# A change to a kernel

A Trainium2 kernel in Tile for eight cores. Each change is traced through the code before it is run; then its result is given, and at the end why.

## The reference

~~~python
import jax, jax.numpy as jnp
from jax import lax
import numpy as np
D_MODEL = 4096
BATCH = 1
SEQ = 256
DEPTH = 1
D_MIX = D_MODEL
W_LRU = D_MIX // 2
W_ATT = D_MIX - W_LRU
LRU_BLOCKS = 16
LRU_BW = W_LRU // LRU_BLOCKS
CONV_W = 4
C_RG = 8.0
N_HEADS = 16
HEAD_DIM = W_ATT // N_HEADS
GRID_W = 64
WIN_R = 8
WIN_C = 16
EPS = 1e-6
D_IN = 2 * W_LRU + 4 * W_ATT
kernel_name = "hybrid_rglru_natten_parallel_heads"
def rms_norm(x, g):
    x32 = x.astype(jnp.float32)
    y = x32 * lax.rsqrt(jnp.mean(x32 * x32, axis=-1, keepdims=True) + EPS)
    return (y * g.astype(jnp.float32)).astype(x.dtype)
def _lin_combine(left, right):
    a_l, b_l = left
    a_r, b_r = right
    return a_l * a_r, a_r * b_l + b_r
def rglru_bidir(xa, conv_w, conv_b, wa, ba, wx, bx, lam):
    B, S, W = xa.shape
    xp = jnp.pad(xa, ((0, 0), (CONV_W // 2, CONV_W - 1 - CONV_W // 2), (0, 0)))
    xc = sum(xp[:, j:j + S] * conv_w[j] for j in range(CONV_W)) + conv_b
    xb = xc.reshape(B, S, LRU_BLOCKS, LRU_BW)
    r = jax.nn.sigmoid((jnp.einsum('bsnk,enkj->ebsnj', xb, wa).reshape(2, B, S, W)
                        + ba[:, None, None]).astype(jnp.float32))
    i = jax.nn.sigmoid((jnp.einsum('bsnk,enkj->ebsnj', xb, wx).reshape(2, B, S, W)
                        + bx[:, None, None]).astype(jnp.float32))
    log_a = -C_RG * r * jax.nn.softplus(-lam.astype(jnp.float32))[:, None, None]
    a = jnp.exp(log_a)
    b = jnp.sqrt(-jnp.expm1(2.0 * log_a)) * (i * xc.astype(jnp.float32)[None])
    _, h_f = lax.associative_scan(_lin_combine, (a[0], b[0]), axis=1)
    _, h_b = lax.associative_scan(_lin_combine, (a[1], b[1]), axis=1, reverse=True)
    return (h_f + h_b).astype(xa.dtype)
def neighbourhood_attention(q, k, v, rpb):
    B, S, H, Dh = q.shape
    rows = S // GRID_W
    kr = min(WIN_R, rows)
    kc = WIN_C
    scale = Dh ** -0.5
    qg = q.reshape(B, rows, GRID_W, H, Dh)
    kg = k.reshape(B, rows, GRID_W, H, Dh)
    vg = v.reshape(B, rows, GRID_W, H, Dh)
    col = jnp.arange(GRID_W)
    c_start = jnp.clip(col - kc // 2, 0, GRID_W - kc)
    col_idx = c_start[:, None] + jnp.arange(kc)
    col_off = col_idx - col[:, None] + (WIN_C - 1)
    def row_block(args):
        r, q_row = args
        r_start = jnp.clip(r - kr // 2, 0, rows - kr)
        row_idx = r_start + jnp.arange(kr)
        ridx = row_idx[:, None, None]
        cidx = col_idx[None]
        kb = kg[:, ridx, cidx]
        vb = vg[:, ridx, cidx]
        row_off = row_idx - r + (WIN_R - 1)
        bias = rpb[:, row_off[:, None, None], col_off[None]]
        bias = jnp.transpose(bias, (0, 2, 1, 3)).astype(jnp.float32)
        s = jnp.einsum('bchd,bkcwhd->bhckw', q_row, kb).astype(jnp.float32) * scale + bias
        p = jax.nn.softmax(s.reshape(B, H, GRID_W, kr * kc), axis=-1)
        p = p.reshape(B, H, GRID_W, kr, kc).astype(v.dtype)
        return jnp.einsum('bhckw,bkcwhd->bchd', p, vb)
    out = lax.map(row_block, (jnp.arange(rows), jnp.moveaxis(qg, 1, 0)))
    return jnp.moveaxis(out, 0, 1).reshape(B, S, H * Dh)
def hybrid_layer(x, cond, norm_g, w_ada, b_ada, w_in, conv_w, conv_b, lru_wa, lru_ba,
                 lru_wx, lru_bx, lru_lambda, rpb, gn_lru, gn_att, w_out):
    B, S, D = x.shape
    mod = cond @ w_ada + b_ada
    shift, scl, gate = jnp.split(mod, 3, axis=-1)
    h = rms_norm(x, norm_g) * (1.0 + scl[:, None]) + shift[:, None]
    p = h @ w_in
    cuts = [W_LRU, 2 * W_LRU, 2 * W_LRU + W_ATT, 2 * W_LRU + 2 * W_ATT, 2 * W_LRU + 3 * W_ATT]
    xa, ga, q, k, v, gb = jnp.split(p, cuts, axis=-1)
    ya = rglru_bidir(xa, conv_w, conv_b, lru_wa, lru_ba, lru_wx, lru_bx, lru_lambda)
    ya = rms_norm(ya, gn_lru) * jax.nn.silu(ga)
    yb = neighbourhood_attention(q.reshape(B, S, N_HEADS, HEAD_DIM),
                                 k.reshape(B, S, N_HEADS, HEAD_DIM),
                                 v.reshape(B, S, N_HEADS, HEAD_DIM), rpb)
    yb = rms_norm(yb, gn_att) * jax.nn.silu(gb)
    y = jnp.concatenate([ya, yb], axis=-1) @ w_out
    return x + gate[:, None] * y
def setup_float32(seed: int = 0) -> dict:
    key = jax.random.key(0)
    ks = jax.random.split(key, 20)
    nrm = jax.random.normal
    f32 = jnp.float32
    u = jax.random.uniform(ks[12], (DEPTH, 2, W_LRU), f32, 0.9, 0.999)
    a0 = u ** (1.0 / C_RG)
    return {
        "x": nrm(ks[0], (BATCH, SEQ, D_MODEL), f32),
        "c": nrm(ks[1], (BATCH, D_MODEL), f32),
        "norm_g": 1.0 + 0.01 * nrm(ks[2], (DEPTH, D_MODEL), f32),
        "w_ada": nrm(ks[3], (DEPTH, D_MODEL, 3 * D_MODEL), f32) * (0.5 * D_MODEL ** -0.5),
        "b_ada": 0.01 * nrm(ks[4], (DEPTH, 3 * D_MODEL), f32),
        "w_in": nrm(ks[5], (DEPTH, D_MODEL, D_IN), f32) * D_MODEL ** -0.5,
        "conv_w": nrm(ks[6], (DEPTH, CONV_W, W_LRU), f32) * CONV_W ** -0.5,
        "conv_b": 0.01 * nrm(ks[7], (DEPTH, W_LRU), f32),
        "lru_wa": nrm(ks[8], (DEPTH, 2, LRU_BLOCKS, LRU_BW, LRU_BW), f32) * LRU_BW ** -0.5,
        "lru_ba": 0.01 * nrm(ks[9], (DEPTH, 2, W_LRU), f32),
        "lru_wx": nrm(ks[10], (DEPTH, 2, LRU_BLOCKS, LRU_BW, LRU_BW), f32) * LRU_BW ** -0.5,
        "lru_bx": 0.01 * nrm(ks[11], (DEPTH, 2, W_LRU), f32),
        "lru_lambda": jnp.log(a0) - jnp.log1p(-a0),
        "rpb": 0.1 * nrm(ks[13], (DEPTH, N_HEADS, 2 * WIN_R - 1, 2 * WIN_C - 1), f32),
        "gn_lru": 1.0 + 0.01 * nrm(ks[14], (DEPTH, W_LRU), f32),
        "gn_att": 1.0 + 0.01 * nrm(ks[15], (DEPTH, W_ATT), f32),
        "w_out": nrm(ks[16], (DEPTH, D_MIX, D_MODEL), f32) * D_MIX ** -0.5,
        "final_g": 1.0 + 0.01 * nrm(ks[17], (D_MODEL,), f32),
    }
def reference_float32(x, c, norm_g, w_ada, b_ada, w_in, conv_w, conv_b, lru_wa, lru_ba, lru_wx,
              lru_bx, lru_lambda, rpb, gn_lru, gn_att, w_out, final_g):
    cond = jax.nn.silu(c)
    for l in range(DEPTH):
        x = hybrid_layer(x, cond, norm_g[l], w_ada[l], b_ada[l], w_in[l], conv_w[l], conv_b[l],
                         lru_wa[l], lru_ba[l], lru_wx[l], lru_bx[l], lru_lambda[l], rpb[l],
                         gn_lru[l], gn_att[l], w_out[l])
    return rms_norm(x, final_g)
_drawn_inputs = setup_float32
def setup_float32(seed=0):
    import zlib
    import numpy as np
    out = dict(_drawn_inputs(seed))
    spreads = {}
    factors = {'norm_g': 8.0,
     'b_ada': 6.088,
     'conv_b': 8.0,
     'lru_wa': 3.927,
     'lru_ba': 64.0,
     'lru_bx': 64.0,
     'rpb': 7.263,
     'gn_lru': 62.898,
     'gn_att': 62.475,
     'final_g': 31.851}
    for name, (base, spread) in spreads.items():
        noise = np.random.default_rng([zlib.crc32(name.encode()), seed]).standard_normal(out[name].shape)
        drawn = base * np.exp(spread * noise) if base else spread * noise
        out[name] = __import__('jax').numpy.asarray(drawn.astype(out[name].dtype))
    for name, factor in factors.items():
        out[name] = (out[name] * factor).astype(out[name].dtype)
    return out
def setup_inputs():
    return {k: jnp.asarray(v).astype(jnp.bfloat16) for k, v in setup_float32(0).items()}
def reference(**inputs):
    out = reference_float32(**{k: v.astype(jnp.float32) for k, v in inputs.items()})
    return jax.tree.map(lambda v: v.astype(jnp.bfloat16), out)
~~~

## The kernel

This version passes the check below.

~~~python
import contextlib
import numpy as np
import ml_dtypes
import concourse.tile as tile
import concourse.bass as bass
from concourse import mybir
from concourse.replica_groups import get_dma_mask_from_physical, logical_to_physical_core_id
BF = mybir.dt.bfloat16
F32 = mybir.dt.float32
AF = mybir.ActivationFunctionType
ALU = mybir.AluOpType
AX = mybir.AxisListType
CORES = ("core_a", "core_b", "hbm")
GROUPS = [list(range(8))]
NEG = -1e30
EPS = 1e-6
def input_shard_spec():
    return {
        "conv_w": (None, None, CORES),
        "conv_b": (None, CORES),
        "lru_wa": (None, None, CORES, None, None),
        "lru_ba": (None, None, CORES),
        "lru_wx": (None, None, CORES, None, None),
        "lru_bx": (None, None, CORES),
        "lru_lambda": (None, None, CORES),
        "rpb": (None, CORES, None, None),
        "gn_lru": (None, CORES),
        "gn_att": (None, CORES),
        "w_out": (None, None, CORES),
        "final_g": (CORES,),
    }
def _tables():
    ident = np.eye(128, dtype=np.float32)
    mask = np.zeros((128, 64), np.float32)
    for p in range(128):
        c = 63 - p % 64
        s = min(max(c - 8, 0), 48)
        row = np.full(64, NEG, np.float32)
        row[s:s + 16] = 0.0
        mask[p] = row
    return np.concatenate([ident, mask], axis=1).astype(ml_dtypes.bfloat16)
def kernel(tc, ins, outs):
    nc = tc.nc
    st = contextlib.ExitStack()
    with st:
        sb = st.enter_context(tc.sbuf_pool(name="sb", bufs=1))
        wp = st.enter_context(tc.sbuf_pool(name="wp", bufs=10))
        ps = st.enter_context(tc.psum_pool(name="ps", bufs=1))
        dr = st.enter_context(tc.tile_pool(name="dr", bufs=1, space=bass.MemoryType.DRAM))
        st.enter_context(tc.manual_schedule())
        _body(tc, nc, ins, outs, sb, wp, ps, dr)
def _body(tc, nc, ins, outs, sb, wp, ps, dr):
    x = ins["x"][0]
    w_in = ins["w_in"][0].rearrange("(k p) c -> p k c", p=128)
    w_ada = ins["w_ada"][0].rearrange("(d p) c -> p d c", p=128)
    w_out = ins["w_out"][0].rearrange("(k p) c -> p k c", p=128)
    out = outs[0][0]
    SYNC = mybir.DependencyInfo(mybir.DependencyClass.Sync, mybir.DependencyReason.DATA)
    table = nc.inline_tensor(_tables(), name="const_table")
    COL0 = {"xa": 0, "ga": 2048, "q": 4096, "k": 6144, "v": 8192, "gb": 10240}
    SECS = ("xa", "q", "k", "v", "ga", "gb")
    big = []
    def load(out_ap, in_ap, kib):
        d = nc.sync.dma_start(out=out_ap, in_=in_ap)
        ahead = 0
        for prev, size in reversed(big):
            ahead += size
            if ahead >= 1000:
                tc.add_manual_dep(d.ins, prev.ins.name, SYNC, reason="throttle")
                break
        big.append((d, kib))
        return d
    def wtile(name):
        return wp.tile([128, 4112], BF, name=name, tag="w")[:, 0:4096]
    xt = [sb.tile([128, 4112], BF, name=f"xt{t}", tag="b8", bufs=3) for t in range(2)]
    stA = sb.tile([128, 128], BF, name="stA")
    stB = sb.tile([64, 128], BF, name="stB")
    tabs = sb.tile([128, 192], BF, name="tabs")
    load(xt[0][:, 0:2048], x[0:128, 0:2048], 0)
    load(xt[0][:, 2048:4096], x[0:128, 2048:4096], 0)
    nc.scalar.dma_start(out=tabs[:], in_=table[:, :])
    nc.scalar.dma_start(out=stA[96:128, :], in_=ins["c"][0].rearrange("(r q) -> r q", q=128))
    nc.scalar.dma_start(out=stA[64:96, :], in_=ins["norm_g"][0].rearrange("(r q) -> r q", q=128))
    nc.scalar.dma_start(out=stA[0:64, :], in_=ins["b_ada"][0, 0:8192].rearrange("(r q) -> r q", q=128))
    load(xt[1][:, 0:2048], x[128:256, 0:2048], 256)
    load(xt[1][:, 2048:4096], x[128:256, 2048:4096], 256)
    pid = nc.sync.partition_id()
    pid_a = nc.scalar.partition_id()
    pid_g = nc.gpsimd.partition_id()
    wa_t, win_t = {}, {}
    def load_ada(c):
        for s in (1, 0):
            w = wtile("wa").rearrange("p (d e) -> p d e", d=4)
            for d in range(4):
                load(w[:, d:d + 1], w_ada[:, bass.ds(pid * 4 + d, 1), s * 4096 + c * 1024:s * 4096 + (c + 1) * 1024], 256)
            wa_t[c, s] = w
    def load_quarter(c, names):
        w = wtile("wq").rearrange("p (s k e) -> p s k e", s=2, k=8)
        for i, s in enumerate(names):
            for k in range(0, 8, 4):
                load(w[:, i, k:k + 4], w_in[:, c * 8 + k:c * 8 + k + 4, bass.ds(pid * 256 + COL0[s], 256)], 256)
            for k in range(8):
                win_t[s, c * 8 + k] = w[:, i, k, :]
    halves = {}
    def load_half(s, ks=range(0, 16, 4)):
        if s not in halves:
            halves[s] = wtile("wh").rearrange("p (k e) -> p k e", k=16)
        w = halves[s]
        for k in ks:
            load(w[:, k:k + 4], w_in[:, 16 + k:20 + k, bass.ds(pid * 256 + COL0[s], 256)], 256)
        for k in range(16):
            win_t[s, 16 + k] = w[:, k, :]
    nc.vector.memset(stB[:], 0.0)
    ones = sb.tile([128, 128], BF, name="ones")
    nc.vector.memset(ones[:], 1.0)
    half = sb.tile([128, 2], F32, name="half")
    junk = sb.tile([128, 1], F32, name="junk")
    nc.vector.memset(half[:], -0.5)
    epsc = sb.tile([128, 1], F32, name="epsc")
    nc.vector.memset(epsc[:], EPS)
    rp = sb.tile([14, 128], BF, name="rp")
    nc.vector.memset(rp[:], 0.0)
    xpad = sb.tile([128, 2, 259], F32, name="xpad")
    nc.vector.memset(xpad[:], 0.0)
    rows = {}
    pos = [0]
    def srow(name, ap, n, eng=nc.gpsimd):
        rows[name] = pos[0]
        eng.dma_start(out=stB[pos[0]:pos[0] + n, :], in_=ap)
        pos[0] += n
    srow("bgt", ins["b_ada"][0, bass.ds(pid_g * 512 + 8192, 512)].rearrange("(r q) -> r q", q=128), 4)
    srow("fg", ins["final_g"][:].rearrange("(r q) -> r q", q=128), 4)
    srow("cw", ins["conv_w"][0].rearrange("t (n q) -> (t n) q", q=128), 8)
    srow("cb", ins["conv_b"][0].rearrange("(n q) -> n q", q=128), 2)
    srow("ba", ins["lru_ba"][0].rearrange("e (n q) -> (e n) q", q=128), 4)
    srow("bx", ins["lru_bx"][0].rearrange("e (n q) -> (e n) q", q=128), 4)
    srow("lam", ins["lru_lambda"][0].rearrange("e (n q) -> (e n) q", q=128), 4)
    ident = tabs[:, 0:128]
    maskneg = tabs[0:64, 128:192]
    flip = sb.tile([64, 192], BF, name="flip")
    nc.vector.memset(flip[:], 0.0)
    nc.vector.tensor_copy(flip[:, 64:128], tabs[0:64, 63::-1])
    load_ada(0)
    load_quarter(0, ("xa", "q"))
    nc.sync.dma_start(out=rp[0:7, 48:79], in_=ins["rpb"][0, 0, 4:11, :])
    nc.sync.dma_start(out=rp[7:14, 48:79], in_=ins["rpb"][0, 1, 4:11, :])
    load_ada(1)
    rpd = dr.tile([14, 128], BF, name="rpd")
    nc.sync.dma_start(out=rpd[:], in_=rp[:])
    srow("gl", ins["gn_lru"][0].rearrange("(n q) -> n q", q=128), 2, nc.sync)
    srow("ga", ins["gn_att"][0].rearrange("(n q) -> n q", q=128), 2, nc.sync)
    load_quarter(0, ("k", "v"))
    load_quarter(0, ("ga", "gb"))
    lw = {}
    hm = [sb.tile([64, 7, 64], BF, name=f"hm{h}") for h in range(2)]
    rpa = rpd[:]
    def bank(tag, shape, name, dtype=F32):
        return ps.tile(shape, dtype, name=name, tag=tag, bufs=1)
    xT = sb.tile([128, 32, 256], F32, name="xT", tag="t32")
    hT = sb.tile([128, 32, 256], BF, name="hT")
    hflat = hT[:].rearrange("p k t -> p (k t)")
    ssx = sb.tile([128, 2, 2], F32, name="ssx")
    rsx = sb.tile([128, 2], F32, name="rsx")
    dgx = sb.tile([128, 2, 2, 128], BF, name="dgx")
    xres = sb.tile([128, 2, 512], BF, name="xres")
    def xstat(t):
        nc.scalar.activation(hflat[:, t * 4096:t * 4096 + 2048], xt[t][:, 0:2048], AF.Square, accum_out=ssx[:, t, 0:1])
        nc.vector.scalar_tensor_tensor(hflat[:, t * 4096 + 2048:(t + 1) * 4096], xt[t][:, 2048:4096], 1.0, xt[t][:, 2048:4096], ALU.mult, ALU.mult, accum_out=ssx[:, t, 1:2])
        r1 = rsx[:, t:t + 1]
        nc.vector.tensor_add(r1, ssx[:, t, 0:1], ssx[:, t, 1:2])
        nc.vector.tensor_scalar(r1, r1, 1.0 / 4096, EPS, ALU.mult, ALU.add)
        nc.gpsimd.tensor_tensor(r1, r1, half[:, 0:1], ALU.pow)
    def xdiag(t):
        r1 = rsx[:, t:t + 1]
        nc.vector.tensor_scalar(dgx[:, t, 0, :], ident, r1, None, ALU.mult)
        nc.vector.scalar_tensor_tensor(dgx[:, t, 1, :], ident, r1, dgx[:, t, 0, :], ALU.mult, ALU.subtract)
    xstat(0)
    xdiag(0)
    xstat(1)
    def keep_warm(n):
        wup = bank("tp", [128, 128], "wup")
        for i in range(n):
            nc.tensor.matmul(wup[:], lhsT=ones[:], rhs=ones[:], start=True, stop=True)
    keep_warm(64)
    colA = bank("gv", [128, 128], "colA", BF)
    nc.tensor.transpose(colA[:], stA[:], ident)
    condb = sb.tile([128, 32], BF, name="condb")
    nc.scalar.activation(condb[:], colA[:, 96:128], AF.Silu)
    condm = sb.tile([128, 4], BF, name="condm")
    nc.scalar.copy(condm[:], condb[:, bass.ds(pid_a * 4, 4)])
    gcol = sb.tile([128, 32], F32, name="gcol")
    nc.vector.tensor_copy(gcol[:], colA[:, 64:96])
    bmod = sb.tile([128, 4, 16], F32, name="bmod")
    nc.vector.tensor_scalar(bmod[:, :, 0:8], colA[:, 32:64].rearrange("p (c k) -> p c k", c=4), 1.0, 0.125, ALU.add, ALU.mult)
    nc.vector.tensor_scalar(bmod[:, :, 8:16], colA[:, 0:32].rearrange("p (c k) -> p c k", c=4), 0.125, None, ALU.mult)
    def xtrans(t, g):
        tp = bank("a_" + SECS[g % 6], [128, 4, 128], "tpx")
        for i in range(4):
            xs = xt[t][:, (g * 4 + i) * 128:(g * 4 + i + 1) * 128]
            nc.tensor.matmul(tp[:, i, :], lhsT=xs, rhs=dgx[:, t, 0, :], start=True, stop=False)
            nc.tensor.matmul(tp[:, i, :], lhsT=xs, rhs=dgx[:, t, 1, :], start=False, stop=True)
        if g % 2 == 0:
            nc.scalar.copy(xT[:, g * 4:(g + 1) * 4, t * 128:(t + 1) * 128], tp[:])
        else:
            nc.vector.tensor_copy(xT[:, g * 4:(g + 1) * 4, t * 128:(t + 1) * 128], tp[:])
    def gemv(gv, c, s):
        for d in range(4):
            for j in range(8):
                o = (1 - s) * 8 + j
                nc.tensor.matmul(gv[:, o:o + 1], lhsT=wa_t[c, s][:, d, j * 128:(j + 1) * 128], rhs=condm[:, d:d + 1],
                                 start=(s == 1 and d == 0 and j == 0), stop=(s == 0 and d == 3 and j == 7), skip_group_check=True)
    incs = {}
    mas = [sb.tile([128, 8, 16], F32, name=f"ma{c}") for c in range(4)]
    mst = contextlib.ExitStack()
    mcc = mst.enter_context(tc.collective(replica_groups=GROUPS, shared_outs=[m[:] for m in mas], sems=4))
    def mod_send(c, gv):
        part = sb.tile([128, 16], F32, name=f"part{c}")
        nc.vector.tensor_add(part[:], gv[:], bmod[:, c, :])
        incs[c] = mcc.remote_dma_broadcast_einops(mas[c][:], part[:], remote_sem=mcc.sems[c], repeat="R p f -> S p R f")
    def modulate(c):
        red = sb.tile([128, 16], F32, name=f"red{c}")
        mcc.wait_inc(mcc.sems[c], incs[c], acquire=[mas[c][:]])
        nc.vector.tensor_reduce(red[:], mas[c][:].rearrange("p r f -> p f r"), AX.X, ALU.add)
        nc.vector.tensor_mul(red[:, 0:8], red[:, 0:8], gcol[:, c * 8:(c + 1) * 8])
        for j in range(8):
            kt = c * 8 + j
            if j % 3 == 2 or j == 7:
                nc.scalar.activation(hT[:, kt, :], xT[:, kt, :], AF.Identity, scale=red[:, j:j + 1], bias=red[:, 8 + j:9 + j])
            else:
                nc.vector.tensor_scalar(hT[:, kt, :], xT[:, kt, :], red[:, j:j + 1], red[:, 8 + j:9 + j], ALU.mult, ALU.add)
    for g in range(4):
        xtrans(0, g)
    xdiag(1)
    for g in range(4, 8):
        xtrans(0, g)
    gv = bank("gv", [128, 16], "gv")
    for g in range(2):
        xtrans(1, g)
    gemv(gv, 0, 1)
    xtrans(1, 2)
    gemv(gv, 0, 0)
    mod_send(0, gv)
    for g in range(3, 8):
        xtrans(1, g)
    for t in range(2):
        nc.scalar.copy(xres[:, t, :], xt[t][:, bass.ds(pid_a * 512, 512)])
    accs = {}
    def section(s, ks):
        if s not in accs:
            accs[s] = bank("a_" + s, [128, 2, 256], "acc_" + s)
        for kt in ks:
            for i in range(2):
                wt = win_t[s, kt]
                a = accs[s][:, i, :]
                fl = dict(start=(kt == 0 and i == 0), stop=(kt == 31), skip_group_check=True)
                if s == "v":
                    nc.tensor.matmul(a, lhsT=hT[:, kt, i * 128:(i + 1) * 128], rhs=wt, **fl)
                else:
                    nc.tensor.matmul(a, lhsT=wt[:, i * 128:(i + 1) * 128], rhs=hT[:, kt, :], **fl)
    load_quarter(1, ("xa", "q"))
    load_ada(2)
    load_quarter(1, ("k", "v"))
    load_half("xa", (0, 4))
    load_ada(3)
    load_quarter(1, ("ga", "gb"))
    load_half("xa", (8, 12))
    for nm in ("lru_wa", "lru_wx"):
        w = sb.tile([128, 4, 128], BF, name=nm)
        load(w[:], ins[nm][0].rearrange("e n k j -> k (e n) j"), 240)
        lw[nm] = w
    def load_bias(h):
        hsrc = bass.AP(tensor=rpa.tensor, offset=rpa.offset + h * 7 * 128, ap=[[1, 64], [128, 7], [1, 64]])
        load(hm[h][:], hsrc, 105)
    load_half("q")
    for i in range(4):
        load_half("k", (4 * i,))
        if i % 2 == 0:
            load_bias(i // 2)
    load_half("ga")
    for s in ("v", "gb"):
        load_half(s)
    def gemv_send(c):
        gv = bank("gv", [128, 16], "gv")
        gemv(gv, c, 1)
        gemv(gv, c, 0)
        mod_send(c, gv)
    keep_warm(8)
    modulate(0)
    section("xa", range(0, 8))
    section("q", range(0, 8))
    gemv_send(1)
    for s in ("k", "v", "ga"):
        section(s, range(0, 8))
    section("gb", range(0, 8))
    modulate(1)
    section("xa", range(8, 16))
    colB = bank("tp", [128, 64], "colB", BF)
    nc.tensor.transpose(colB[:], stB[:], ident[0:64, 0:64])
    cols = sb.tile([128, 64], F32, name="cols")
    nc.vector.tensor_copy(cols[:], colB[:])
    def col(name, i=0, n=1):
        return cols[:, rows[name] + i:rows[name] + i + n]
    sp = sb.tile([128, 4], F32, name="sp")
    sp2 = sb.tile([128, 4], F32, name="sp2")
    nc.scalar.activation(sp[:], col("lam", 0, 4), AF.Abs)
    nc.scalar.activation(sp[:], sp[:], AF.Exp, scale=-1.0)
    nc.scalar.activation(sp[:], sp[:], AF.Ln, bias=1.0)
    nc.vector.tensor_scalar(sp2[:], col("lam", 0, 4), -1.0, 0.0, ALU.mult, ALU.max)
    nc.vector.tensor_add(sp[:], sp[:], sp2[:])
    m4 = sb.tile([128, 4], F32, name="m4")
    p2 = sb.tile([128, 4], F32, name="p2")
    nc.vector.tensor_scalar(m4[:], sp[:], -4.0, None, ALU.mult)
    nc.vector.tensor_scalar(p2[:], sp[:], 2.0, None, ALU.mult)
    bh = sb.tile([128, 8], F32, name="bh")
    nc.vector.tensor_scalar(bh[:], cols[:, rows["ba"]:rows["ba"] + 8], 0.5, None, ALU.mult)
    dgf = sb.tile([128, 4, 128], BF, name="dgf", tag="dg")
    for j in range(4):
        nc.vector.tensor_scalar(dgf[:, j, :], ident, col("fg", j), None, ALU.mult)
    section("q", range(8, 16))
    gemv_send(2)
    for s in ("k", "v"):
        section(s, range(8, 16))
    fgp = bank("tp", [128, 512], "fgp")
    nc.tensor.matmul(fgp[:], lhsT=ones[:], rhs=dgf[:].rearrange("p a b -> p (a b)"), start=True, stop=True)
    fgb = sb.tile([128, 512], BF, name="fgb")
    nc.vector.tensor_copy(fgb[:], fgp[:])
    modulate(2)
    section("xa", range(16, 24))
    gemv_send(3)
    section("ga", range(8, 16))
    section("gb", range(8, 16))
    modulate(3)
    mst.close()
    section("xa", range(24, 32))
    xc = sb.tile([128, 2, 256], F32, name="xc")
    xb = sb.tile([128, 2, 256], BF, name="xb")
    for n in range(2):
        nc.scalar.copy(xpad[:, n, 2:258], accs["xa"][:, n, :])
    for n in range(2):
        nc.vector.tensor_scalar(xc[:, n, :], xpad[:, n, 0:256], col("cw", n), col("cb", n), ALU.mult, ALU.add)
        for tap in range(1, 4):
            nc.vector.scalar_tensor_tensor(xc[:, n, :], xpad[:, n, tap:tap + 256], col("cw", tap * 2 + n), xc[:, n, :], ALU.mult, ALU.add)
        nc.vector.tensor_copy(xb[:, n, :], xc[:, n, :])
    section("q", range(16, 28))
    QS = 128.0 ** -0.5
    qT = sb.tile([128, 2, 2, 256], BF, name="qT")
    kT = sb.tile([128, 2, 2, 256], BF, name="kT")
    lt = sb.tile([128, 2, 4, 2, 256], F32, name="lt", tag="t32")
    def gates(n):
        thr, thi, av, tv = (lt[:, n, i] for i in range(4))
        for gi, (nm, dst, tag) in enumerate((("lru_wa", thr, "a_xa"), ("lru_wx", thi, "tp"))):
            gp = bank(tag, [128, 2, 256], "gp")
            for e in range(2):
                nc.tensor.matmul(gp[:, e, :], lhsT=lw[nm][:, e * 2 + n, :], rhs=xb[:, n, :], start=True, stop=True)
            for e in range(2):
                b = gi * 4 + e * 2 + n
                nc.scalar.activation(dst[:, e, :], gp[:, e, :], AF.Tanh, scale=0.5, bias=bh[:, b:b + 1])
        for e in range(2):
            k = e * 2 + n
            nc.scalar.activation(tv[:, e, :], thr[:, e, :], AF.Tanh, scale=p2[:, k:k + 1], bias=p2[:, k:k + 1])
        for e in range(2):
            k = e * 2 + n
            nc.scalar.activation(av[:, e, :], thr[:, e, :], AF.Exp, scale=m4[:, k:k + 1], bias=m4[:, k:k + 1])
        nc.vector.scalar_tensor_tensor(thi, thi, 1.0, xc[:, n:n + 1, :].to_broadcast([128, 2, 256]), ALU.add, ALU.mult)
    hh = sb.tile([128, 2, 2, 256], F32, name="hh")
    def lru_pre(n, eng):
        thr, thi, av, tv = (lt[:, n, i] for i in range(4))
        if eng is nc.vector:
            eng.scalar_tensor_tensor(thi, av, 1.0, thi, ALU.add, ALU.mult)
        else:
            eng.tensor_scalar(thr, av, 1.0, None, ALU.add)
            eng.tensor_tensor(thi, thi, thr, ALU.mult)
    def lru_post(n, eng):
        thr, thi, av, tv = (lt[:, n, i] for i in range(4))
        eng.tensor_tensor(tv, tv, thi, ALU.mult)
    def scans(n):
        thr, thi, av, tv = (lt[:, n, i] for i in range(4))
        nc.vector.tensor_tensor_scan(hh[:, 0, n, :], av[:, 0, :], tv[:, 0, :], 0.0, ALU.mult, ALU.add)
        nc.vector.tensor_tensor_scan(hh[:, 1, n, ::-1], av[:, 1, ::-1], tv[:, 1, ::-1], 0.0, ALU.mult, ALU.add)
    gates(0)
    section("q", range(28, 32))
    section("k", range(16, 18))
    gates(1)
    nc.vector.tensor_scalar(qT[:, 0], accs["q"][:], QS, None, ALU.mult)
    nc.vector.scalar_tensor_tensor(qT[:, 1], accs["q"][:], QS, qT[:, 0], ALU.mult, ALU.subtract)
    lru_pre(1, nc.gpsimd)
    lru_pre(0, nc.vector)
    for n in range(2):
        nc.scalar.activation(lt[:, n, 3], lt[:, n, 3], AF.Sqrt)
    section("k", range(18, 32))
    for h in range(2):
        nc.vector.tensor_add(hm[h][:], hm[h][:], maskneg[:, None, :].to_broadcast([64, 7, 64]))
    nc.vector.tensor_copy(kT[:, 0], accs["k"][:])
    nc.vector.tensor_sub(kT[:, 1], accs["k"][:], kT[:, 0])
    lru_post(1, nc.gpsimd)
    lru_post(0, nc.vector)
    scans(0)
    nc.vector.tensor_add(hh[:, 0, 0], hh[:, 0, 0], hh[:, 1, 0])
    ya = hh[:, 0]
    def silu2(nm):
        th = sb.tile([128, 2, 256], BF, name="th" + nm)
        sg = sb.tile([128, 2, 256], BF, name="sg" + nm)
        nc.scalar.activation(th[:], accs[nm][:], AF.Tanh, scale=0.5)
        nc.vector.scalar_tensor_tensor(sg[:], th[:], 1.0, accs[nm][:], ALU.add, ALU.mult)
        return sg
    stp = {}
    def stats(s, nm):
        s2 = sb.tile([128, 2, 256], BF, name="s2" + nm)
        nc.scalar.activation(s2[:], s, AF.Square)
        stp[nm] = bank("gv", [128, 2], "st" + nm)
        for t in range(2):
            for n in range(2):
                nc.tensor.matmul(stp[nm][:, t:t + 1], lhsT=s2[:, n, t * 128:(t + 1) * 128], rhs=ones[:, 0:1], start=(n == 0), stop=(n == 1))
    section("ga", range(16, 32))
    scans(1)
    nc.vector.tensor_add(hh[:, 0, 1], hh[:, 0, 1], hh[:, 1, 1])
    sg_a = silu2("ga")
    section("v", range(16, 32))
    stats(ya, "a")
    ally = {}
    def exchange(nm, y, g, sg, st):
        pay = sb.tile([128, 514], BF, name="pay" + nm)
        for n in range(2):
            nc.vector.scalar_tensor_tensor(pay[:, n * 256:(n + 1) * 256], y[:, n, :], col(g, n), sg[:, n, :], ALU.mult, ALU.mult)
        nc.vector.tensor_copy(pay[:, 512:514], stp[st][:])
        al = sb.tile([128, 8, 514], BF, name="all" + nm, tag="b8", bufs=3)
        with tc.collective(replica_groups=GROUPS, shared_outs=[al[:]], sems=1) as cc:
            inc = cc.remote_dma_broadcast_einops(al[:], pay[:], remote_sem=cc.sems[0], repeat="R p f -> S p R f")
            cc.wait_inc(cc.sems[0], inc, acquire=[al[:]])
        ally[nm] = al
    exchange("ga", ya, "gl", sg_a, "a")
    vv = sb.tile([128, 2, 256], BF, name="vv")
    nc.scalar.copy(vv[:], accs["v"][:])
    wo, gtw = [], []
    for q in range(4):
        w = wtile("wo").rearrange("p (k e) -> p k e", k=8)
        for a in range(0, 8, 2):
            load(w[:, a:a + 2, :], w_out[:, q * 8 + a:q * 8 + a + 2, :], 256)
        wo.append(w)
    for hf in range(2):
        for q in range(2):
            w = wtile("wg").rearrange("p (k e) -> p k e", k=16)
            for a, b in ((0, 4), (4, 8), (8, 12), (12, 16)) if (hf, q) != (1, 1) else ((0, 4), (4, 8), (8, 12), (12, 14), (14, 16)):
                load(w[:, a:b, :], w_ada[:, q * 16 + a:q * 16 + b, bass.ds(pid * 512 + 8192 + hf * 256, 256)], (b - a) * 64)
            gtw.append(w)
    za = [wp.tile([128, 4112], BF, name=f"za{t}", tag="w").rearrange("p (r c) -> p r c", r=8) for t in range(2)]
    nc.gpsimd.memset(za[0], 1.0)
    P = sb.tile([128, 4, 256], BF, name="P")
    mx = sb.tile([128, 4], F32, name="mx")
    sm = sb.tile([128, 4], F32, name="sm")
    Ss = []
    for h in range(2):
        S = bank(("a_q", "a_k")[h], [128, 2, 256], "S")
        for t in range(2):
            for rr in range(2):
                m0 = 3 - rr - 2 * t
                nc.tensor.matmul(S[:, t, :], lhsT=flip[:, 64 - rr * 64:192 - rr * 64], rhs=hm[h][:, m0:m0 + 4, :].rearrange("p a b -> p (a b)"),
                                 start=(t == 0 and rr == 0), stop=False, skip_group_check=True)
        for t in range(2):
            ts_ = slice(t * 128, (t + 1) * 128)
            for i, (a, b) in enumerate(((0, 0), (1, 0), (0, 1))):
                nc.tensor.matmul(S[:, t, :], lhsT=qT[:, a, h, ts_], rhs=kT[:, b, h, :], start=False, stop=(i == 2), skip_group_check=True)
        Ss.append(S)
    for h in range(2):
        nc.vector.tensor_reduce(mx[:, 2 * h:2 * h + 2], Ss[h][:], AX.X, ALU.max, negate=True)
    for h in range(2):
        for t in range(2):
            i = 2 * h + t
            nc.scalar.activation(P[:, i, :], Ss[h][:, t, :], AF.Exp, bias=mx[:, i:i + 1], accum_out=sm[:, i:i + 1])
    nc.vector.reciprocal(sm[:], sm[:])
    for i in range(4):
        nc.vector.tensor_scalar(P[:, i, :], P[:, i, :], sm[:, i:i + 1], None, ALU.mult)
    section("gb", range(16, 30))
    PT = sb.tile([128, 2, 2, 256], BF, name="PT")
    pt = bank("tp", [128, 2, 2, 256], "pt", BF)
    for h in range(2):
        for kt in range(2):
            for t in range(2):
                nc.tensor.transpose(pt[:, h, kt, t * 128:(t + 1) * 128], P[:, 2 * h + t, kt * 128:(kt + 1) * 128], ident)
    nc.vector.tensor_copy(PT[:], pt[:])
    section("gb", range(30, 32))
    gate_b = silu2("gb")
    def oproj(o, hf, nm, t, ks=range(16)):
        al = ally[nm]
        for kk in ks:
            r, n = kk // 2, kk % 2
            nc.tensor.matmul(o[:], lhsT=al[:, r, n * 256 + t * 128:n * 256 + (t + 1) * 128], rhs=wo[hf * 2 + kk // 8][:, kk % 8, :], start=(kk == 0), stop=(kk == 15))
    def token_scale(hf, nm, f):
        ss = sb.tile([128, 2], F32, name=f"ss{hf}")
        nc.vector.tensor_reduce(ss[:], ally[nm][:, :, 512:514].rearrange("p r t -> p t r"), AX.X, ALU.add)
        nc.vector.tensor_scalar(ss[:], ss[:], (0.25 if hf == 0 else 1.0) / 2048, EPS, ALU.mult, ALU.add)
        nc.gpsimd.tensor_tensor(ss[:], ss[:], half[:], ALU.pow)
        nc.vector.tensor_scalar(ss[:], ss[:], f, None, ALU.mult)
        return ss
    def gate_gemv(hf, ks):
        for d in ks:
            for j in range(2):
                nc.tensor.matmul(gvg[:, hf * 2 + j:hf * 2 + j + 1], lhsT=gtw[hf * 2 + d // 16][:, d % 16, j * 128:(j + 1) * 128], rhs=condb[:, d:d + 1],
                                 start=False, stop=(hf == 1 and d == 23 and j == 1), skip_group_check=True)
    gbp = [None, None]
    def gate_rows(hf, ks):
        for d in ks:
            if d == 24:
                gbp[hf] = bank("a_gb", [128, 256], "gbp1")
            nc.tensor.matmul(gbp[hf][:], lhsT=condrep[:, d - 24, :], rhs=gtw[hf * 2 + d // 16][:, d % 16, :], start=(d == 24), stop=(d == 31), skip_group_check=True)
    dgts = {}
    def gate_diag(hf):
        gt = sb.tile([128, 2], F32, name=f"gt{hf}")
        nc.vector.tensor_copy(gt[:], gvg[:, hf * 2:hf * 2 + 2])
        dgts[hf] = sb.tile([128, 2, 128], BF, name=f"dgt{hf}")
        for j in range(2):
            nc.vector.tensor_scalar(dgts[hf][:, j, :], ident, gt[:, j:j + 1], None, ALU.mult)
    def gate_spread(hf):
        if hf == 0:
            gbp[hf] = bank("a_ga", [128, 256], "gbp0")
        nc.tensor.matmul(gbp[hf][:], lhsT=ones[:], rhs=dgts[hf][:].rearrange("p a b -> p (a b)"), start=(hf == 0), stop=(hf == 0), skip_group_check=True)
    zvs = {}
    def zmul(hf, t):
        cs = slice(hf * 256, (hf + 1) * 256)
        zvs[hf, t] = sb.tile([128, 256], BF, name=f"zv{hf}{t}")
        nc.vector.tensor_mul(zvs[hf, t][:], u[t][:, cs], gbp[hf][:])
    def zrest(hf, t):
        cs = slice(hf * 256, (hf + 1) * 256)
        zv = zvs[hf, t]
        zj = sb.tile([128, 256], BF, name=f"zj{hf}{t}")
        nc.vector.tensor_add(zv[:], zv[:], xres[:, t, cs])
        with nc.allow_low_precision(reason="two partial sums of squares per core, rounded once for the exchange"):
            nc.scalar.activation(zj[:], zv[:], AF.Square, accum_out=za[t][:, 0, 512 + hf:513 + hf])
        nc.vector.tensor_mul(za[t][:, 0, cs], zv[:], fgb[:, cs])
    o = [[bank("a_" + SECS[t], [128, 512], f"o0{t}") for t in range(2)], None]
    fin = sb.tile([128, 4, 512], F32, name="fin", tag="t32")
    yA = [fin[:, t] for t in range(2)]
    u = [fin[:, 2 + t] for t in range(2)]
    oproj(o[0][0], 0, "ga", 0, range(0, 2))
    yb = bank("a_v", [128, 2, 256], "yb")
    for h in range(2):
        for kt in range(2):
            nc.tensor.matmul(yb[:, h, :], lhsT=vv[:, kt, h * 128:(h + 1) * 128], rhs=PT[:, h, kt, :], start=(kt == 0), stop=(kt == 1))
    oproj(o[0][0], 0, "ga", 0, range(2, 6))
    stats(yb[:], "b")
    exchange("gb", yb, "ga", gate_b, "b")
    nc.gpsimd.memset(za[1], 1.0)
    o[1] = [bank("a_" + SECS[2 + t], [128, 512], f"o1{t}") for t in range(2)]
    condrep = sb.tile([128, 8, 128], BF, name="condrep")
    nc.vector.tensor_copy(condrep[:], condb[:, 24:32].rearrange("p (d o) -> p d o", o=1).to_broadcast([128, 8, 128]))
    sA = token_scale(0, "ga", 0.25)
    oproj(o[0][0], 0, "ga", 0, range(6, 8))
    oproj(o[0][1], 0, "ga", 1, range(0, 8))
    gvg = bank("gv", [128, 4], "gvg")
    nc.tensor.matmul(gvg[:], lhsT=stB[0:4, :], rhs=ident[0:4, 0:4], start=True, stop=False, skip_group_check=True)
    nc.scalar.activation(junk[:], epsc[:], AF.Sqrt)
    for t in range(2):
        oproj(o[0][t], 0, "ga", t, range(8, 16))
        nc.scalar.activation(yA[t], o[0][t][:], AF.Copy, scale=sA[:, t:t + 1])
    zst = contextlib.ExitStack()
    zcc = zst.enter_context(tc.collective(replica_groups=GROUPS, shared_outs=za, sems=4))
    sB = token_scale(1, "gb", 0.5)
    oproj(o[1][0], 1, "gb", 0)
    nc.vector.scalar_tensor_tensor(u[0], o[1][0][:], sB[:, 0:1], yA[0], ALU.mult, ALU.add)
    gate_gemv(0, range(0, 16))
    oproj(o[1][1], 1, "gb", 1, range(0, 8))
    gate_gemv(0, range(16, 32))
    gate_diag(0)
    oproj(o[1][1], 1, "gb", 1, range(8, 16))
    gate_spread(0)
    gate_gemv(1, range(0, 24))
    nc.vector.scalar_tensor_tensor(u[1], o[1][1][:], sB[:, 1:2], yA[1], ALU.mult, ALU.add)
    zmul(0, 0)
    gate_diag(1)
    zrest(0, 0)
    gate_rows(1, range(24, 30))
    gate_spread(1)
    gate_rows(1, range(30, 32))
    zmul(0, 1)
    zrest(0, 1)
    zmul(1, 0)
    zrest(1, 0)
    zmul(1, 1)
    zrest(1, 1)
    for arm in tc.SwitchCoreId([mybir.EngineType.Pool], n=128):
        rank = arm.logical % 8
        home = logical_to_physical_core_id(arm.logical - rank)
        if rank == 0:
            total = sum(get_dma_mask_from_physical(logical_to_physical_core_id(arm.logical + k), home).bit_count() for k in range(1, 8))
            zcc.wait_entry_barrier(synchronizes=[])
            for i in (0, 2, 1, 3):
                zcc.wait_inc(zcc.sems[i], total, acquire=[za[i // 2]])
            continue
        for i in (0, 2, 1, 3):
            cs = (slice(0, 256), slice(256, 514))[i % 2]
            zcc.remote_dma(za[i // 2][:, rank, cs], za[i // 2][:, 0, cs], remote_sem=zcc.sems[i], pid=home % 8, routing_id=arm.pa.rid,
                           dma_engine_mask=get_dma_mask_from_physical(arm.pa.phys, home))
    for t in range(2):
        rz = sb.tile([128, 1], F32, name=f"rz{t}")
        nc.vector.tensor_reduce(rz[:], za[t][:, :, 512:514], AX.XY, ALU.add)
        nc.scalar.activation(rz[:], rz[:], AF.Sqrt, scale=1.0 / 4096, bias=epsc[:])
        nc.vector.reciprocal(rz[:], rz[:])
        for r0, r1 in ((0, 1), (1, 3), (3, 8)) if t == 0 else ((0, 4), (4, 8)):
            nc.vector.tensor_scalar(za[t][:, r0:r1, 0:512], za[t][:, r0:r1, 0:512], rz[:], None, ALU.mult)
            nc.sync.dma_start(out=out[t * 128:(t + 1) * 128, r0 * 512:r1 * 512].rearrange("p (r c) -> p r c", r=r1 - r0), in_=za[t][:, r0:r1, 0:512])
    zst.close()
~~~

## The check

Each version is built for the chip and then run in the instruction-level simulator with its race detector on. The run must end, and the outputs must be finite and agree with the reference within bounds. A version can fail by a data race, a semaphore race, a deadlock, NaN or inf, wrong values, a read of memory that it has not written, or a refusal by the build. The simulator fills memory that was never written with NaN and refuses most reads of bytes that still belong to an earlier tile. Tile gives a tile its slot at its first write; tiles of one tag take their slots in the order in which the code first writes them, while other ready work may be reordered; a deadlock over slots is found when the kernel is built.

## Change 1, to the kernel above

~~~diff
--- before.py
+++ after.py
@@ -135,6 +135,10 @@
     srow("ba", ins["lru_ba"][0].rearrange("e (n q) -> (e n) q", q=128), 4)
     srow("bx", ins["lru_bx"][0].rearrange("e (n q) -> (e n) q", q=128), 4)
     srow("lam", ins["lru_lambda"][0].rearrange("e (n q) -> (e n) q", q=128), 4)
+    nc.gpsimd.dma_start(out=rp[0:7, 48:79], in_=ins["rpb"][0, 0, 4:11, :])
+    nc.gpsimd.dma_start(out=rp[7:14, 48:79], in_=ins["rpb"][0, 1, 4:11, :])
+    srow("gl", ins["gn_lru"][0].rearrange("(n q) -> n q", q=128), 2, nc.gpsimd)
+    srow("ga", ins["gn_att"][0].rearrange("(n q) -> n q", q=128), 2, nc.gpsimd)
     ident = tabs[:, 0:128]
     maskneg = tabs[0:64, 128:192]
     flip = sb.tile([64, 192], BF, name="flip")
@@ -142,13 +146,8 @@
     nc.vector.tensor_copy(flip[:, 64:128], tabs[0:64, 63::-1])
     load_ada(0)
     load_quarter(0, ("xa", "q"))
-    nc.sync.dma_start(out=rp[0:7, 48:79], in_=ins["rpb"][0, 0, 4:11, :])
-    nc.sync.dma_start(out=rp[7:14, 48:79], in_=ins["rpb"][0, 1, 4:11, :])
     load_ada(1)
     rpd = dr.tile([14, 128], BF, name="rpd")
-    nc.sync.dma_start(out=rpd[:], in_=rp[:])
-    srow("gl", ins["gn_lru"][0].rearrange("(n q) -> n q", q=128), 2, nc.sync)
-    srow("ga", ins["gn_att"][0].rearrange("(n q) -> n q", q=128), 2, nc.sync)
     load_quarter(0, ("k", "v"))
     load_quarter(0, ("ga", "gb"))
     lw = {}
@@ -178,7 +177,7 @@
     xdiag(0)
     xstat(1)
     def keep_warm(n):
-        wup = bank("tp", [128, 128], "wup")
+        wup = bank("gv", [128, 128], "wup")
         for i in range(n):
             nc.tensor.matmul(wup[:], lhsT=ones[:], rhs=ones[:], start=True, stop=True)
     keep_warm(64)
@@ -193,16 +192,21 @@
     bmod = sb.tile([128, 4, 16], F32, name="bmod")
     nc.vector.tensor_scalar(bmod[:, :, 0:8], colA[:, 32:64].rearrange("p (c k) -> p c k", c=4), 1.0, 0.125, ALU.add, ALU.mult)
     nc.vector.tensor_scalar(bmod[:, :, 8:16], colA[:, 0:32].rearrange("p (c k) -> p c k", c=4), 0.125, None, ALU.mult)
+    tps = {}
     def xtrans(t, g):
-        tp = bank("a_" + SECS[g % 6], [128, 4, 128], "tpx")
+        tag = {(1, 6): "tp", (1, 7): "a_gb"}.get((t, g), "a_" + SECS[g % 6])
+        tp = tps[t, g] = bank(tag, [128, 4, 128], "tpx")
         for i in range(4):
             xs = xt[t][:, (g * 4 + i) * 128:(g * 4 + i + 1) * 128]
             nc.tensor.matmul(tp[:, i, :], lhsT=xs, rhs=dgx[:, t, 0, :], start=True, stop=False)
             nc.tensor.matmul(tp[:, i, :], lhsT=xs, rhs=dgx[:, t, 1, :], start=False, stop=True)
+        if (t, g) not in ((1, 6), (1, 7)):
+            xcopy(t, g)
+    def xcopy(t, g):
         if g % 2 == 0:
-            nc.scalar.copy(xT[:, g * 4:(g + 1) * 4, t * 128:(t + 1) * 128], tp[:])
+            nc.scalar.copy(xT[:, g * 4:(g + 1) * 4, t * 128:(t + 1) * 128], tps[t, g][:])
         else:
-            nc.vector.tensor_copy(xT[:, g * 4:(g + 1) * 4, t * 128:(t + 1) * 128], tp[:])
+            nc.vector.tensor_copy(xT[:, g * 4:(g + 1) * 4, t * 128:(t + 1) * 128], tps[t, g][:])
     def gemv(gv, c, s):
         for d in range(4):
             for j in range(8):
@@ -240,10 +244,9 @@
     xtrans(1, 2)
     gemv(gv, 0, 0)
     mod_send(0, gv)
+    nc.gpsimd.dma_start(out=rpd[:], in_=rp[:])
     for g in range(3, 8):
         xtrans(1, g)
-    for t in range(2):
-        nc.scalar.copy(xres[:, t, :], xt[t][:, bass.ds(pid_a * 512, 512)])
     accs = {}
     def section(s, ks):
         if s not in accs:
@@ -286,6 +289,10 @@
         mod_send(c, gv)
     keep_warm(8)
     modulate(0)
+    for g in (6, 7):
+        xcopy(1, g)
+    for t in range(2):
+        nc.scalar.copy(xres[:, t, :], xt[t][:, bass.ds(pid_a * 512, 512)])
     section("xa", range(0, 8))
     section("q", range(0, 8))
     gemv_send(1)
@@ -320,15 +327,15 @@
     gemv_send(2)
     for s in ("k", "v"):
         section(s, range(8, 16))
-    fgp = bank("tp", [128, 512], "fgp")
-    nc.tensor.matmul(fgp[:], lhsT=ones[:], rhs=dgf[:].rearrange("p a b -> p (a b)"), start=True, stop=True)
-    fgb = sb.tile([128, 512], BF, name="fgb")
-    nc.vector.tensor_copy(fgb[:], fgp[:])
     modulate(2)
     section("xa", range(16, 24))
     gemv_send(3)
     section("ga", range(8, 16))
     section("gb", range(8, 16))
+    fgp = bank("tp", [128, 512], "fgp")
+    nc.tensor.matmul(fgp[:], lhsT=ones[:], rhs=dgf[:].rearrange("p a b -> p (a b)"), start=True, stop=True)
+    fgb = sb.tile([128, 512], BF, name="fgb")
+    nc.vector.tensor_copy(fgb[:], fgp[:])
     modulate(3)
     mst.close()
     section("xa", range(24, 32))
~~~

### Trace

**1. Hunks in order.**
- H1 adds four gpsimd DMAs after the `lam` row: two into `rp[0:7]` and `rp[7:14]`, and `gl`, `ga` into `stB`.
- H2 removes the same four from sync, and removes sync's `rpd` write.
- H3 moves `wup` from PSUM tag `tp` to `gv`.
- H4 adds the dict `tps`, gives (1,6) tag `tp` and (1,7) tag `a_gb` (formerly `a_xa`, `a_q`), and splits the evacuation into `xcopy`, withheld for those two.
- H5 puts the `rpd` write on gpsimd after `mod_send(0, gv)` and removes the `xres` copies.
- H6 puts `xcopy(1,6)`, `xcopy(1,7)` and the `xres` copies after `modulate(0)`.
- H7 moves `fgp` (tag `tp`) and `fgb` from before `modulate(2)` to after `section("gb", range(8, 16))`.

**2. H1, rows of `stB`.** Does any row index move? `pos` runs bgt 0, fg 4, cw 8, cb 16, ba 18, bx 22, lam 26, then gl 30 and ga 32, ending at 34 of 64. The earlier order gave the same numbers. `nc.vector.memset(stB[:], 0.0)` comes earlier in the code and overlaps every row, so Tile orders memset before DMA. The reader is the transpose `colB`, much later. The values are unchanged.

**3. H1, `rp`.** `nc.vector.memset(rp[:], 0.0)` precedes both DMAs in the code, and the two destinations are disjoint partitions 0..6 and 7..13. The source is `ins["rpb"]` and the dtype is the same on both sides, so no cast arises; gpsimd may issue plain DMAs in any case. The DMAs also need no register of another engine: their indices are constants.

**4. H2 and H5, `rpd`: is it written before it is read?** `rpa = rpd[:]` now runs in Python before any write to `rpd`. It is only a view. `hsrc` is built inside `load_bias`, first called in the `load_half("k", (4 * i,))` loop at i = 0. In code order that is after `mod_send(0, gv)` and the line `nc.gpsimd.dma_start(out=rpd[:], in_=rp[:])`. The view at that moment has a symbolic tensor, as does `wtile(...)`, whose view is also taken before its load.

The access recorded for `load(hm[h][:], hsrc, 105)` names `rpa.tensor`, the tensor the gpsimd DMA wrote, so a cross-queue read-after-write edge exists. The Trainium skill says a queue does not order two dependent DMAs and a completion semaphore must; Tile emits that wait both for rp→rpd and for rpd→hm. The reach of the source is offset h·896 + 63 + 6·128 + 63 = 894 + h·896, at most 1790 of 1792 elements. It is in bounds.

**5. H5, can the gpsimd placement stall sync?** The `rpd` DMA stands behind gpsimd's `pow` instructions and whatever part of `mod_send(0)` runs there (the engine of that call is not in the printed lines). `mod_send(0)` needs `part0`, thus `gv`, `condm` and `wa_t[0,*]`. Those weights are the first `wp` tiles: slots 1 and 2 of 10, with no release needed. Sync reaches `load_bias(0)` after tiles beyond the tenth, whose slots await gemv 0 and later sections. Nothing that gpsimd needs before `rpd` sits behind `load_bias` on sync. No cycle closes.

**6. H3, bank `gv`.** First writes in order: `wup`, `colA`, `gv` of chunk 0, `wup` again, `gv` of chunk 1, and so on.
- The first `wup` is written by TensorE only and never read, so `colA` follows on the same queue.
- `colA` has readers Silu, `gcol` and two `bmod` instructions, all before the chunk-0 `gv`; its first matmul waits for them.
- The second `wup` must wait for `nc.vector.tensor_add(part[:], gv[:], ...)` of `mod_send(0)`. VectorE issues that before the copies of (1,3), (1,5) and `modulate(0)`, so it depends on nothing later.
- Chunk 1 starts with `start=True` at s = 1, d = 0, j = 0, which clears the whole bank's bits left by `wup`; later columns find clear bits and overwrite. The values are right.

**7. H4, banks for the t = 1 trips.** g = 0: `a_xa`; g = 3: `a_v`; g = 5: `a_gb`, with `xcopy(1,5)` on VectorE at once; g = 6: `tp`; g = 7: `a_gb` again. Trip 7 waits for `xcopy(1,5)`, which precedes it in VectorE's order and needs only trip 5's matmuls. Trip 6 finds `tp` with no earlier tile, since `wup` left it. Within a tile, each i opens with `start=True` and closes before i + 1 opens, so the cleared bits hurt no open group. Each tile is 4·128·4 = 2048 bytes, one bank.

**8. H6, banks held over `keep_warm(8)` and `modulate(0)`.** Would a tile of `tp` or `a_gb` be wanted before the release? Between trip 7 and the copies TensorE has only `keep_warm(8)`, now in `gv`. With `wup` still in `tp` the order of first writes would stay legal, but the copy would hold TensorE back until `modulate(0)`; the tag move avoids that.

Next users: `a_gb` at `section("gb", range(0, 8))`, and `tp` at `colB` after `modulate(1)`. Both follow `xcopy` in code. `xcopy(1,6)` sits on ScalarE behind the modulate activations, `xcopy(1,7)` on VectorE behind the reduce and wait. The wait needs every core's `mod_send(0)`, which is issued earlier on every core, so it ends.

**9. H6, the data in `xT`.** `modulate(0)` reads kt 0..7, groups 0 and 1. Groups 6 and 7 fill kt 24..31, tokens 128..255, read first by `modulate(3)`, after both copies. `modulate(1)` and `modulate(2)` stop at kt 23. No unwritten read arises. `tps[t, g]` retains the tile handles, and t = 0, g = 6 takes the immediate branch because the tuple test names t = 1 only.

**10. H6, `xres` and slots of `b8`.** `xt[0]` and `xt[1]` now live until after `modulate(0)`. The tag has three slots: the third goes to `allga`, and `allgb` takes a released one; both are written long after. `xres` is read first in `zrest`. The index uses `pid_a`, ScalarE's own value, and ScalarE still executes the copy.

**11. H7, `fgp`.** `tp` order is (1,6), `colB`, `fgp`, then `gp` for `lru_wx`, then `pt`. `colB` is released by the `cols` copy. `fgp` reads `dgf`, made on VectorE before `gemv_send(2)`. It is one matmul of 512 fp32 columns, one bank. The copy to `fgb` stands on VectorE ahead of `modulate(3)`; the matmul needs only sections up to `gb` 8..16, which need `hT` through `modulate(1)`. The `gp` in `tp` comes after `modulate(3)`. `fgb` is first read in `zrest`. VectorE waiting there for TensorE does not delay chunk 3's send: `gemv_send(3)` precedes both.

**12. Collision between engines.** ScalarE reads `tp` and VectorE reads `a_gb`, while TensorE next runs in `gv`, `a_xa` and `a_q`. These are distinct banks, and same-bank pairs carry Tile's edges.

**13. Weighing.** Every moved write keeps its reader behind it, and both long-held banks are released before their next user in every queue. The riskiest new access is the read of `rpd` across queues; `load(hm[h][:], hsrc, 105)`, coming after the gpsimd write and naming the same tensor, closes it. A residual doubt is how the unseen collective call shares gpsimd with that DMA. The forecast is a pass.

Verdict before the run: it passes the check (chance of passing: 88 in 100).

### Result

The version passed the check.

## Why change 1 passed

A near version produced NaN or inf:

~~~text
concourse.bass_interp.WorkerFailure: Worker process crashed during simulation: 1 (exit code 1), 2 (exit code 1), 3 (exit code 1), 4 (exit code 1), 5 (exit code 1), 6 (exit code 1), 7 (exit code 1), 8 (exit code 1)
Worker 1 raised bass_rust.NonfiniteError: rpd_177 has 28672 nan elements, 100%
(The other workers' errors are in this exception's `raised`, and on stderr.)
~~~

From that version to this one:

~~~diff
--- before.py
+++ after.py
@@ -245,4 +245,5 @@
     gemv(gv, 0, 0)
     mod_send(0, gv)
+    nc.gpsimd.dma_start(out=rpd[:], in_=rp[:])
     for g in range(3, 8):
         xtrans(1, g)
@@ -296,5 +297,4 @@
     section("q", range(0, 8))
     gemv_send(1)
-    nc.gpsimd.dma_start(out=rpd[:], in_=rp[:])
     for s in ("k", "v", "ga"):
         section(s, range(0, 8))
~~~

The riskiest move is the write of `rpd`, from sync to gpsimd and later in the code. Tile builds its edges from accesses as the code reaches them, so in straight code, without a dependency added by hand, only a write reached before a read makes that read wait for it. `rpa = rpd[:]` is merely a view. The real reader is `load(hm[h][:], hsrc, 105)`, called through `load_bias` in the loop of `load_half("k", (4 * i,))`. The passing version has `nc.gpsimd.dma_start(out=rpd[:], in_=rp[:])` directly after `mod_send(0, gv)`, ahead of that loop. The kernel before the change was protected by its sync write, earlier still.

The near version wrote `rpd` after `gemv_send(1)`, hence after both `load_bias` calls. The load had no earlier write to wait for and read DRAM still filled with NaN. The message names `rpd_177` and 28672 NaN elements, 100%. `hsrc` reads 64 · 7 · 64 = 28672 elements, so the count fits one bias load. The message does not name the reading instruction, but `load_bias` holds the only read of `rpd` in the code, and the count is exactly that of one such load.

The rule comes from the Tile notes and the code. The Trainium skill adds that a DMA reading what another wrote must wait on that DMA's completion semaphore, which Tile emits once the edge exists.

On a chip. No chip run of this version is shown, and a pass in the simulator leaves that open.

The trace in hindsight. The forecast was right. Step 4 decided it: it placed the `rpd` write before `load_bias` in code order and recorded the edge.

Step 11 is false in "the matmul needs only sections up to `gb` 8..16, which need `hT` through `modulate(1)`". TensorE issues `section("xa", range(16, 24))` before `fgp`, and kt 16 to 23 come from `modulate(2)`. The conclusion stands, since `modulate(2)` also precedes the `fgb` copy on VectorE.

Step 2 names the transpose `colB` as the reader of `stB`, but it is not the only one: the first `gvg` matmul reads `stB[0:4, :]` later still. Rows 0 to 3 are not touched by the change, so that conclusion stands as well.

Steps 5 and 13 rested on the unprinted engine of the collective call; the pass settles that doubt for the simulator.

To carry over. When a DMA that fills a DRAM scratch tile is moved later or to another queue, find the first call that actually reads the tile, through any helper or hand-built access pattern, and check that the write still comes before it in the code.
